# A change to a kernel

A Trainium2 kernel in Tile. Each change is traced through the code before it is run; then its result is given, and at the end why.

## The inputs

From the reference program:

~~~python
D_MODEL = 1024
BATCH = 1
SEQ = 256
DEPTH = 2
GRID_W = 64
CTX_LEN = 256
BLOCK_Q = 128
RET_CHUNK = 128
ROPE_THETA = 10000.0
EPS = 1e-6
RET_HEADS = 8
RET_HEAD_DIM = 64
GQA_HEADS = 8
GQA_KV_HEADS = 2
GQA_HEAD_DIM = 64
GQA_GROUP = GQA_HEADS // GQA_KV_HEADS
MLA_HEADS = 8
MLA_Q_RANK = 384
MLA_KV_RANK = 256
MLA_NOPE = 64
MLA_ROPE = 32
MLA_V = 64
FFN_DIM = 2816
N_EXPERTS = 8
TOP_K = 2
EXPERT_DIM = 3584
RET_W = RET_HEADS * RET_HEAD_DIM
GQA_QW = GQA_HEADS * GQA_HEAD_DIM
GQA_KW = GQA_KV_HEADS * GQA_HEAD_DIM
L0_WIDTHS = (RET_W, RET_W, RET_W, RET_W, GQA_QW, GQA_KW, GQA_KW)
L0_IN = sum(L0_WIDTHS)
L0_SPLITS = tuple(int(v) for v in np.cumsum(L0_WIDTHS)[:-1])
L1_WIDTHS = (MLA_Q_RANK, MLA_KV_RANK, MLA_ROPE)
L1_IN = sum(L1_WIDTHS)
L1_SPLITS = tuple(int(v) for v in np.cumsum(L1_WIDTHS)[:-1])
kernel_name = "hybrid_retention_gqa_mla_moe_dit"
~~~

The reference program's inputs, by name, type and shape:

~~~text
x: float32 [1, 256, 1024]
c: float32 [1, 1024]
ctx: float32 [1, 256, 1024]
c_ctx: float32 [1024]
l0_ada_w: float32 [1024, 6144]
l0_ada_b: float32 [6144]
l0_norm1_g: float32 [1024]
l0_norm2_g: float32 [1024]
l0_w_in: float32 [1024, 2816]
l0_ret_log_decay: float32 [2, 8]
l0_q_norm_g: float32 [64]
l0_k_norm_g: float32 [64]
l0_w_out: float32 [1024, 1024]
l0_ffn_w1: float32 [1024, 2816]
l0_ffn_w3: float32 [1024, 2816]
l0_ffn_w2: float32 [2816, 1024]
l1_ada_w: float32 [1024, 6144]
l1_ada_b: float32 [6144]
l1_norm1_g: float32 [1024]
l1_norm2_g: float32 [1024]
l1_w_in: float32 [1024, 672]
l1_q_lora_g: float32 [384]
l1_kv_lora_g: float32 [256]
l1_w_uq: float32 [384, 768]
l1_w_ukv: float32 [256, 1024]
l1_q_nope_g: float32 [64]
l1_q_rope_g: float32 [32]
l1_k_nope_g: float32 [64]
l1_k_rope_g: float32 [32]
l1_w_out: float32 [512, 1024]
l1_router: float32 [1024, 8]
l1_exp_w1: float32 [8, 1024, 3584]
l1_exp_w3: float32 [8, 1024, 3584]
l1_exp_w2: float32 [8, 3584, 1024]
~~~

## The kernel

This version passes the check below. Parts that the changes do not touch are left out, as marked.

~~~python
from contextlib import ExitStack
import concourse.bass as bass
import concourse.tile as tile
from concourse import mybir
from concourse.masks import make_identity
from concourse._compat import with_exitstack
F32 = mybir.dt.float32
F32R = mybir.dt.float32r
I32 = mybir.dt.int32
AF = mybir.ActivationFunctionType
ALU = mybir.AluOpType
AX = mybir.AxisListType
# ... lines 13 to 19 left out
NE = 8
NJ = ED // 512
CAP = 96
MAGIC = float(0x5F3759DF)
BANKS = {"mm": 2, "S": 2, "T": 2, "o": 1, "ada": 1}
class Split:
# ... lines 26 to 31 left out
    def L(self, k, cs):
        return self.part(self.ls, k, cs)
class SplitRow:
# ... lines 35 to 38 left out
    def L(self, k, cs):
        return self.l[:, k:k + 1].to_broadcast([P, cs.stop - cs.start])
@with_exitstack
def hybrid_kernel(ctx: ExitStack, tc: tile.TileContext, i, out):
# ... lines 43 to 48 left out
    units = ctx.enter_context(tc.tile_pool(name="units", bufs=2))
# ... lines 50 to 54 left out
    def psum(tag):
        return psp.tile([P, 512], F32, tag=tag, bufs=BANKS[tag], name=nm("ps"))
# ... lines 57 to 60 left out
    UR = (units, "uraw", 2)
    rings = {"raw": [UR] * 2, "H": [(units, "uH", 2)] * 2, "L": [(units, "uL", 2)] * 2}
    ringpos = {"raw": 0, "H": 0, "L": 0}
    def ring_tile(kind):
        pool, tag, n = rings[kind][ringpos[kind] % len(rings[kind])]
        ringpos[kind] += 1
        return pool.tile([P, 2048], F32 if kind == "raw" else F32R, tag=tag, bufs=n, name=nm(tag))
    def load_unit(src, shape):
        n = shape[0] * shape[1]
        t = ring_tile("raw")
        nc.sync.dma_start(v3(t[:, :n], shape[0]), src)
        return t
    def split_to(H, L, src, inorder=False):
        h = ACT.copy(H, src)
        l = DVE.tensor_sub(L, src, H.bitcast(F32))
# ... lines 76 to 78 left out
    def split_unit(src, shape):
        n = shape[0] * shape[1]
        raw = load_unit(src, shape)
        H, L = ring_tile("H"), ring_tile("L")
        split_to(H[:, :n], L[:, :n], raw[:, :n])
        return v3(H[:, :n], shape[0]), v3(L[:, :n], shape[0])
    def w_src(w, k0, kn, c0, cn):
        return w[k0 * P:(k0 + kn) * P, c0:c0 + cn].rearrange("(k p) c -> p k c", p=P)
    def tok(t):
        return slice(t * P, (t + 1) * P)
    def unit_rows(o, X, wh, wl, k0, kn, ktiles, ts_):
        for k in range(kn):
            mm(o, X.H(k0 + k, ts_), wh[:, k, :], k0 + k == 0, False)
            mm(o, X.L(k0 + k, ts_), wh[:, k, :], False, False)
        for k in range(kn):
            mm(o, X.H(k0 + k, ts_), wl[:, k, :], False, k0 + k == ktiles - 1)
    def rows_gemm(X, w, ktiles, c0, cn, toks, tags, kmax=4, w0=0):
        ps = {t: psum(tag) for t, tag in zip(toks, tags)}
        for k0 in range(0, ktiles, kmax):
            kn = min(kmax, ktiles - k0)
            wh, wl = split_unit(w_src(w, w0 + k0, kn, c0, cn), (kn, cn))
            for t in toks:
                unit_rows(ps[t][:, :cn], X, wh, wl, k0, kn, ktiles, tok(t))
# ... lines 102 to 114 left out
    def block_cols(o, wh, wl, bs, X, cs):
        for k in range(KD):
            mm(o, wh[:, k, bs], X.H(k, cs), k == 0, False)
            mm(o, wh[:, k, bs], X.L(k, cs), False, False)
        for k in range(KD):
            mm(o, wl[:, k, bs], X.H(k, cs), False, k == KD - 1)
    def interleave(*lists):
        todo = []
        for n, l in enumerate(lists):
            total, at = sum(c for c, _ in l), 0
            for c, f in l:
                todo.append(((at + c / 2) / total, n, f))
                at += c
        for _, _, f in sorted(todo, key=lambda x: x[:2]):
            f()
    def rstd(ms, n, scale=None):
# ... lines 131 to 134 left out
        if scale is None:
# ... lines 136 to 176 left out
    class Ada:
# ... lines 178 to 187 left out
        def step(self, n=1):
            for _ in range(n):
                if self.k == KD:
                    return
                raw = self.load(self.k)
                for j in range(4):
                    PE.matmul(self.ps[32 * j:32 * j + 32, :], sil[:, self.k, :], raw[:, 512 * j:512 * j + 512],
# ... lines 195 to 221 left out
    def gate_rows(row, j0, s, pool, tag, bufs=1):
# ... lines 223 to 233 left out
    def norm_rows(xr, pool, junk=None, tag="xn", act=()):
        ms = small.tile([P, 2], F32, tag="ms", name=nm("ms"))
        xn = []
        if not junk:
            both = pool.tile([P, 2, D], F32, tag=tag, bufs=1, name=nm("xn"))
        for t in range(2):
            o = pool.tile([P, D], F32, tag=junk, bufs=1, name=nm("xn")) if junk else both[:, t, :]
            ACT.activation(o, xr[:, t, :], AF.Square, scale=1.0 / 32.0, accum_out=ms[:, t:t + 1])
            xn.append(xr[:, t, :] if junk else o)
        rs = rstd(ms, 2)
        for t in range(2):
            if t in act:
                ACT.activation(xn[t], xr[:, t, :], AF.Identity, scale=rs[:, t:t + 1])
            else:
                DVE.tensor_scalar(xn[t], xr[:, t, :], rs[:, t:t + 1], None, op0=ALU.mult)
        return xn
    def mod_split(xn, s1, sh, s, pool, X, col0, hft="hf", kps=range(KD // 2)):
        for kp in kps:
            ps = psum("T")
            for kk in range(2):
                for t in range(2):
                    transpose(ps[:, kk * 256 + t * P:kk * 256 + (t + 1) * P], xn[t][:, tok(2 * kp + kk)])
            hf = pool.tile([P, 2, 256], F32, tag=hft, bufs=2, name=nm("hf"))
            for kk in range(2):
                k = 2 * kp + kk
                src = ps[:, kk * 256:kk * 256 + 256]
                if kk == 0 and sh is None:
# ... lines 261 to 263 left out
                else:
                    ACT.activation(hf[:, kk, :], src, AF.Identity, scale=s1[:, k, s:s + 1],
                                   bias=0.0 if sh is None else sh[:, k, s:s + 1])
            g, r = 2 * kp // X.per, 2 * kp % X.per
            split_to(X.hs[g][:, r:r + 2, col0:col0 + 256], X.ls[g][:, r:r + 2, col0:col0 + 256], hf)
    def softmax_rows(ps, nk, scale, pool, sums, col, bufs=3):
# ... lines 270 to 309 left out
    xp = ctx.enter_context(tc.tile_pool(name="xp", bufs=1))
# ... lines 311 to 313 left out
    X_TAGS = (("a0", "a2"), ("h0", "h1"))
    def x_tiles(n):
        return [xp.tile([P, 4, 512], F32R, tag=tg, name="x1" + tg) for tg in X_TAGS[n]]
    X = Split(*([t] for t in x_tiles(0)), 4)
    keep_rings = dict(rings)
    CB, H2, H3 = ((xp, t, 1) for t in ("xn", "h2", "h3"))
    rings["raw"] = [UR, UR, CB, H2, H3, UR, UR, H2]
# ... lines 321 to 323 left out
    def ada_loads(q):
        us = [ring_tile("raw") for _ in range(2)]
# ... lines 326 to 346 left out
    xnT = [xp.tile([P, 4, 512], F32, tag=tg, name="xnT" + tg) for tg in ("a1", "a3")]
# ... lines 348 to 354 left out
    def xn_T(s):
        for kp in range(KD // 2):
            ps = psum("S" if kp % 2 else "T")
# ... lines 358 to 364 left out
    ps_bq = {t: psum(tag) for t, tag in zip(TOK, ("mm", "mm", "S", "S"))}
    wbq = {}
    def bq_load(k):
        if k % 4 == 0:
            wbq["H", k // 4], wbq["L", k // 4] = ring_tile("H"), ring_tile("L")
        wbq[k] = lt.tile([P, 512], F32, tag="prob", bufs=4, name=nm("wbq"))
        nc.sync.dma_start(wbq[k], w_in[k * P:(k + 1) * P, 2048:2560])
    def bq_split(k):
        c = tok4(k)
        split_to(wbq["H", k // 4][:, c], wbq["L", k // 4][:, c], wbq[k])
# ... lines 375 to 379 left out
        split_to(X.H(k, slice(0, 512)), X.L(k, slice(0, 512)), hf)
    def tok4(k):
        return slice(512 * (k % 4), 512 * (k % 4) + 512)
    def bq_mm(k):
        H, L, c = wbq["H", k // 4], wbq["L", k // 4], tok4(k)
        for t in TOK:
            mm(ps_bq[t], X.H(k, tok(t)), H[:, c], k == 0, False)
            mm(ps_bq[t], X.L(k, tok(t)), H[:, c], False, False)
            mm(ps_bq[t], X.H(k, tok(t)), L[:, c], False, k == KD - 1)
    for q in range(5):
        if q < 4:
            for k in (2 * q, 2 * q + 1):
                bq_load(k)
            if q < 3:
                loads.append(ada_loads(q + 1))
            if q == 1:
                for l, t in zip((X.hs, X.ls), x_tiles(1)):
                    l.append(t)
# ... lines 398 to 405 left out
    rings["raw"], ringpos["raw"] = keep_rings["raw"], 0
    cb = xp.tile([P, 2048], F32, tag="xn", name="cb")
# ... lines 408 to 436 left out
    def pair_tile(t, name):
        if (name, t // 2) not in pairs_of:
            pairs_of[name, t // 2] = xp.tile([P, 2, D], F32R, tag=f"h{2 + t // 2}", name=nm(name))
# ... lines 440 to 470 left out
    cg = [xp.tile([P, 4, 512], F32R, tag=f"a{2 * n + 1}", name=f"cg{n}") for n in range(2)]
    gst, gqueue = {}, []
    def gqa_scores(t, hp):
# ... lines 474 to 476 left out
        for hf in range(2):
            ps = psum("S")
            for p in range(2):
                mm(ps[:, :nk], gq[t][:, 2 * hp + hf, :], gk[:, hp // 2, p, 512 - nk:512], p == 0, p == 1)
            sps.append(ps)
# ... lines 482 to 486 left out
        gqueue.append((t, hp, nk, pr))
    def gqa_attend():
        t, hp, nk, pr = gqueue.pop(0)
# ... lines 490 to 520 left out
    def rv_evac(u):
        def evac(t, ps):
# ... lines 523 to 530 left out
            for hf in range(2):
                h2 = slice(4 * u + hf, 4 * u + 4, 2)
                split_to(rv[t][:, h2, hf, :], rv[t][:, h2, 1 - hf, :], vc[:, hf::2, :])
        return evac
    def cols_chunks(w, c0, evacs):
        ws = []
        def chunk(b, n, st):
# ... lines 538 to 542 left out
            if n < 2:
                for k in range(4 * n, 4 * n + 4):
                    mm(ps, wh[:, k, tok(b)], X.H(k, slice(0, 512)), k == 0, False)
                    mm(ps, wh[:, k, tok(b)], X.L(k, slice(0, 512)), False, False)
# ... lines 547 to 551 left out
        for b in range(2):
            st = {}
            out.append([(1, lambda b=b, n=n, st=st: chunk(b, n, st)) for n in range(3)])
# ... lines 555 to 571 left out
    for t in (2, 3, 0, 1):
        for hp in range(4):
            if (t, hp) == (3, 0):
                heads.append((0.1, lambda: gqa_pre(0)))
            heads.append((1 if t < 2 else 0.5, lambda t=t, hp=hp: gqa_scores(t, hp)))
            if heads[1:]:
                heads.append((2 if t < 2 else 1, gqa_attend))
# ... lines 579 to 588 left out
    def ret_masks(hp):
        W = []
        for hf in range(2):
# ... lines 592 to 601 left out
            W.append(wf)
# ... lines 603 to 605 left out
    def ret_scores(hp, part):
        qs, ks, _ = PAIRS[part]
        sps = [psum("S"), psum("S")]
# ... lines 609 to 614 left out
        for hf in range(2):
# ... lines 616 to 623 left out
            sts.append(st)
# ... lines 625 to 659 left out
    def wo_load(ch, g):
        raw = ring_tile("raw")
        r3 = v3(raw[:, :], 4)
# ... lines 663 to 668 left out
        H, L = ring_tile("H"), ring_tile("L")
        split_to(H, L, raw)
        wun[ch, g] = v3(H[:, :], 4), v3(L[:, :], 4)
    WO_TAGS = {(0, 0): "mm", (0, 1): "mm", (0, 2): "ada", (0, 3): "S", (1, 0): "o", (1, 1): "S", (1, 2): "mm", (1, 3): "mm"}
    def wo_mm(ch, g, t):
        if (ch, g) not in wun:
# ... lines 675 to 677 left out
        H, L = cg if g else cr
        ps, (wh, wl) = wps[ch, t], wun[ch, g]
        for k in range(4):
            mm(ps, H[:, k, tok(t)], wh[:, k, :], g == 1 and k == 0, False)
            mm(ps, L[:, k, tok(t)], wh[:, k, :], False, False)
        for k in range(4):
            mm(ps, H[:, k, tok(t)], wl[:, k, :], False, g == 0 and k == 3)
    def ret_steps(hp):
        steps = [lambda: ret_scores(hp, "xx")]
        if hp:
            steps.append(lambda: ret_norm(hp - 1))
        steps += [lambda: ret_scores(hp, "xc"), lambda: ret_out(hp, "xx")]
        if hp:
            steps.append(lambda: ret_gate(hp - 1))
        if hp < 3:
            steps.append(lambda: rs.update({("W", hp + 1): ret_masks(hp + 1)}))
# ... lines 694 to 707 left out
    cr = [xp.tile([P, 4, 512], F32R, tag=f"a{n}", name=f"cr{n}") for n in (0, 2)]
# ... lines 709 to 733 left out
    hT = [xp.tile([P, 4, 512], F32R, tag=f"h{n}", name=f"h2{n}") for n in range(4)]
    X2 = Split(hT[:2], hT[2:], 4)
    xn = norm_rows(x_r, xp)
    for t in (2, 3):
        wo_mm(1, 1, t)
    for t in (2, 3):
        mod_split(xn, s2, sh2, 0, lt, X2, 0, kps=(2 * t - 4, 2 * t - 3))
        wo_end(1, t)
    l0.close()
    xq = ctx.enter_context(tc.tile_pool(name="xq", bufs=1))
# ... lines 744 to 748 left out
    xn = norm_rows(c_r, xp, tag="a0")
    mod_split(xn, s2, sh2, 1, ft, X, 256)
# ... lines 751 to 756 left out
    def ffn_act(p1, p3, b, cs):
# ... lines 758 to 761 left out
        split_to(A.H(b, cs), A.L(b, cs), a[:, :n])
    def ffn_pair(part, b0, cs):
        f0, nb, n = PARTS[part][0] + b0, min(2, PARTS[part][1] - b0), cs.stop - cs.start
        ws = [split_unit(w_src(i[w], 0, KD, f0 * P, nb * P), (KD, nb * P)) for w in ("l0_ffn_w1", "l0_ffn_w3")]
        for b in range(nb):
            pp = []
            for w in ws:
                ps = psum("mm")
                block_cols(ps[:, :n], *w, tok(b), X, cs)
                pp.append(ps)
            ffn_act(*pp, b0 + b, cs)
    def ffn_down(part, s):
        f0, nf = PARTS[part]
        for ch in range(2):
            for t, ps in rows_gemm(A, i["l0_ffn_w2"], nf, 512 * ch, 512, (2 * s, 2 * s + 1),
                                   ("S", "S") if ch == 0 else ("T", "T"), w0=f0).items():
                add_gated(ps, (g2x, g2c)[s], (x_r, c_r)[s], t % 2, 512 * ch, 512, ft)
    def new_A():
        aT = [xp.tile([P, 4, 512], F32R, tag=f"a{n}", name=nm(f"a{n}")) for n in range(4)]
        return Split(aT[:2], aT[2:], 4)
    for part in range(2):
# ... lines 783 to 798 left out
        for ch in range(2):
            for t, ps in rows_gemm(A, i["l0_ffn_w2"], nf, 512 * ch, 512, TOK, ("S", "S", "T", "T"), w0=f0).items():
# ... lines 801 to 805 left out
    def new_A1():
        t = [xp.tile([P, 8, 256], F32R, tag=f"a{n}", name=nm(f"a{n}")) for n in range(4)]
# ... lines 808 to 810 left out
    def blk(n, s=1):
# ... lines 812 to 816 left out
        half.append(ps)
# ... lines 818 to 833 left out
    h3x = [xq.tile([P, KD, 256], F32R, tag=f"xp{n}", name=f"h3x{n}") for n in range(2)]
# ... lines 835 to 838 left out
    rout = fa.tile([P, KD, NE], F32, tag="rout", name="rout")
# ... lines 840 to 845 left out
    mk = [xp.tile([96, 8, 256], F32, tag=f"a{2 * n}", name=f"mk{n}") if n == 0 else None for n in range(2)]
    mv = [xp.tile([P, 2, 2, 512], F32R, tag=f"a{2 * n + 1}", name=f"mv{n}") if n == 0 else None for n in range(2)]
    def lora_T(rows, n, gname, X):
        for b in range(n // P):
# ... lines 850 to 855 left out
            split_to(X.H(b, slice(0, 256)), X.L(b, slice(0, 256)), f)
    def lora(ps, n):
        ms = small.tile([P, 2], F32, tag="ms", name=nm("lms"))
        rows = []
        for t in range(2):
            r = ft.tile([P, 384], F32, tag="lr", bufs=2, name=nm("lr"))
            ACT.activation(r[:, :n], ps[t][:, :n], AF.Square, accum_out=ms[:, t:t + 1])
            rows.append(r)
# ... lines 864 to 897 left out
        for ch in range(2):
# ... lines 899 to 902 left out
    def kv_rows(pp, s, tt, kr_, rs2=None):
# ... lines 904 to 906 left out
        for ch in range(2):
            ACT.activation(s3[:, 4 * ch:4 * ch + 4, :], v3(pp[ch][:, :], 4)[:, :, :64], AF.Square, scale=0.125)
        DVE.reduce_sum(kss, s3, axis=AX.X)
        rs = rstd(kss, 8, 1.0 if rs2 is None else rs2[1][:, tt:tt + 1])
        ACT.copy(kr_[:, :, 64:], krr[:, 2 * s + tt, :].unsqueeze(1).to_broadcast([P, 8, 32]))
        for ch in range(2):
            hs = slice(4 * ch, 4 * ch + 4)
            u, rb = v3(pp[ch][:, :], 4)[:, :, :64], rs[:, hs].unsqueeze(2).to_broadcast([P, 4, 64])
            if rs2 is None:
# ... lines 916 to 918 left out
        for ch in range(2):
            u = v3(pp[ch][:, :], 4)[:, :, 64:]
            H, L = (v3(mv[s][:, p, tt, 256 * ch:256 * ch + 256], 4) for p in range(2))
            if rs2 is None:
                split_to(H, L, u)
            else:
                r = rs2[0][:, tt:tt + 1]
                ACT.activation(H, u, AF.Identity, scale=r)
                DVE.scalar_tensor_tensor(L, u, r, H.bitcast(F32), op0=ALU.mult, op1=ALU.subtract)
        return kr_
    def kv_T(kr_, s, tt):
        for ch in range(2):
# ... lines 931 to 936 left out
        for ch in range(2):
# ... lines 938 to 941 left out
        for ch in range(2):
# ... lines 943 to 949 left out
        for ch in range(2):
# ... lines 951 to 960 left out
        for ch in range(2):
# ... lines 962 to 965 left out
    def kr_tile(tag="gx", bufs=1):
        if tag == "xn":
            return v3(xp.tile([P, 2048], F32, tag=tag, name=nm("krx"))[:, :768], 8)
# ... lines 969 to 971 left out
    xn = norm_rows(x_r, xp)
    mod_split(xn, s1, sh1, 0, ft, X3, 0)
# ... lines 974 to 977 left out
    ps_k, ps_b = [psum("S") for _ in range(2)], psum("o")
    for k0 in (0, 4):
        ws = split_unit(w_src(w_in1, k0, 4, 384, 288), (4, 288))
        for t in range(2):
            unit_rows(ps_k[t][:, :288], X3, *ws, k0, 4, KD, tok(t))
        unit_rows(ps_b[:, :288], SHC, *ws, k0, 4, KD, tok(0))
# ... lines 984 to 996 left out
    pk = kv_mm(CK, 0, 0, ws, ("S", "S"))
    lora_T(rows_q, 384, "l1_q_lora_g", CQ)
    k0 = kv_rows(pk, 0, 0, kr_tile())
    pk = kv_mm(CK, 0, 1, ws, ("o", "ada"))
    blk(5)
    k1 = kv_rows(pk, 0, 1, kr_tile("xn"))
    ws = [split_unit(w_src(i["l1_w_uq"], 0, 3, 384 * ch, 384), (3, 384)) for ch in range(2)]
    blk(6)
    kv_T(k0, 0, 0)
    q0 = q_rows(q_mm(0, ws, ("S", "S")), 0)
    blk(7)
    kv_T(k1, 0, 1)
    mqt = xp.tile([96, 2, 4, 256], F32, tag="xn", name="mq")
# ... lines 1010 to 1013 left out
    h3c = [xp.tile([P, KD, 256], F32R, tag=f"h{n}", name=f"h3c{n}") for n in range(2)]
    C3 = Split(h3c[:1], h3c[1:], KD)
    rings["raw"] = [UR] * 2 + [(xq, "xp0", 1), (xq, "xp1", 1), (xp, "h2", 1)]
# ... lines 1017 to 1031 left out
    pc = rows_gemm(A, i["l0_ffn_w2"], nf, 512, 512, (2, 3), ("S", "S"), w0=f0)
# ... lines 1033 to 1037 left out
    for ch in range(2):
# ... lines 1039 to 1048 left out
    for t in range(2):
        r = ft.tile([P, 384], F32, tag="lr", bufs=2, name=nm("lr"))
        DVE.scalar_tensor_tensor(r[:, :256], ps_k[t][:, :256], rs[:, t:t + 1], cbias[:, :256], op0=ALU.mult, op1=ALU.add)
        rows.append(r)
# ... lines 1053 to 1064 left out
    mk[1] = xp.tile([96, 8, 256], F32, tag="a2", name="mk1")
    mv[1] = xp.tile([P, 2, 2, 512], F32R, tag="a3", name="mv1")
# ... lines 1067 to 1069 left out
    pk = [kv_mm(CK, 1, tt, ws, (("S", "S"), ("mm", "mm"))[tt]) for tt in range(2)]
# ... lines 1071 to 1076 left out
    kc.append(kv_rows(pk[1], 1, 1, kr_tile(), (rs2, rs2q)))
# ... lines 1078 to 1081 left out
    o12 = xp.tile([P, 2, 4, 256], F32R, tag="h3", name="o12")
    O = Split([o12[:, 0, :, :]], [o12[:, 1, :, :]], 4)
    xnL = res.tile([P, 2, D], F32R, tag="rc", name="xnL")
    xnH = xq.tile([P, 2, D], F32R, tag="xp0", name="xnH")
    routS = fa.tile([P, KD, NE], F32, tag="routS", name="routS")
    shR = fa.tile([P, NE], F32, tag="shR", name="shR")
    st = {}
    mqueue = []
    def mla_scores(t, h):
        if h % 2 == 0:
            st["sum", t, h // 2] = small.tile([P, 2], F32, tag="msum", name=nm("msum"))
        ps = psum("S")
        for s in range(2):
            mm(ps[:, 256 * s:256 * s + 256], mq[h // 4][:, h % 4, tok(t)], mk[s][:, h, :], True, True)
        mqueue.append(softmax_rows(ps, 512, 96.0 ** -0.5, lt, st["sum", t, h // 2], h % 2, 4))
    def mla_attend(t, hp, between):
        pr = [mqueue.pop(0) for _ in range(2)]
# ... lines 1099 to 1103 left out
        for half in range(2):
# ... lines 1105 to 1110 left out
            pts.append(pt)
            if between:
                between.pop(0)()
# ... lines 1114 to 1130 left out
    def w_out_gated(c):
        raw = load_unit(w_src(i["l1_w_out"], 0, 4, 512 * c, 512), (4, 512))
        for k in range(4):
            nc.gpsimd.tensor_mul(raw[:, 512 * k:512 * k + 512], raw[:, 512 * k:512 * k + 512], g1x[:, 512 * c:512 * c + 512])
        wo_raw.append(raw)
    def out_proj(t, hp):
        if "w" not in st:
            st["w"] = []
            for raw in wo_raw:
                H, L = ring_tile("H"), ring_tile("L")
                split_to(H, L, raw)
                st["w"].append((v3(H[:, :], 4), v3(L[:, :], 4)))
        if hp == 0:
            st["ops"] = [psum("mm") for _ in range(2)]
        for ch in range(2):
# ... lines 1146 to 1148 left out
            mm(ps, O.L(hp, tok(t)), wh[:, hp, :], False, False)
            mm(ps, O.H(hp, tok(t)), wl[:, hp, :], False, hp == 3)
    lg = const.tile([P, 2, NE], F32, tag="lg", name="lg")
    rank = const.tile([P, 2, NE], F32, tag="rank", name="rank")
    m1 = const.tile([P, 2, NE], F32, tag="m1", name="m1")
    m2 = const.tile([P, 2, NE], F32, tag="m2", name="m2")
    sel = const.tile([P, 2, NE], F32, tag="sel", name="sel")
    gat = const.tile([P, 2, NE], F32, tag="gat", name="gat")
    tri = const.tile([P, NE, NE], F32, tag="tri", name="tri")
    nc.sync.dma_start(tri, bass.AP(tensor=i["tri8"].tensor, offset=i["tri8"].offset, ap=[[0, P], [NE, NE], [1, NE]]))
# ... lines 1159 to 1167 left out
    pos = const.tile([P, 2, NE], F32, tag="pos", name="pos")
    zero = fa.tile([P, P], F32R, tag="zero", name="zero")
    ACT.activation(zero, ident, AF.Copy, scale=0.0)
    def route(t, also=lambda n: None):
        ms = small.tile([P, 2], F32, tag="ms2", name=nm("ms2"))
        for ch in range(2):
# ... lines 1174 to 1179 left out
        for ch in range(2):
# ... lines 1181 to 1187 left out
        lps = st["rt"][:, NE * t:NE * t + NE]
        for k in range(KD):
            mm(lps, tT[:, k, :], routS[:, k, :], k == 0, k == KD - 1)
        DVE.tensor_add(ms[:, 0:1], ms[:, 0:1], ms[:, 1:2])
        rs = rstd(ms[:, 0:1], 1)
        ACT.activation(xnH[:, t, :], x_r[:, t, :], AF.Identity, scale=rs)
        also(2)
        DVE.scalar_tensor_tensor(lg[:, t, :], lps, rs, shR, op0=ALU.mult, op1=ALU.add)
        gt = small.tile([P, NE, NE], F32, tag="rgt", bufs=1, name=nm("rgt"))
        eq = small.tile([P, NE, NE], F32, tag="req", bufs=1, name=nm("req"))
        lj = lg[:, t, :].unsqueeze(1).to_broadcast([P, NE, NE])
        le = lg[:, t, :].unsqueeze(2).to_broadcast([P, NE, NE])
        DVE.tensor_tensor(gt, lj, le, op=ALU.is_gt)
        DVE.tensor_tensor(eq, lj, le, op=ALU.is_equal)
        DVE.tensor_mul(eq, eq, tri)
        DVE.tensor_add(gt, gt, eq)
        DVE.reduce_sum(rank[:, t, :], gt, axis=AX.X)
        DVE.tensor_scalar(sel[:, t, :], rank[:, t, :], 1.5, None, op0=ALU.is_lt)
        st["rs", t] = rs
        pps = st["rt"][:, NE * (t + 2):NE * (t + 3)]
        tmp = const.tile([P, NE], F32, tag="rtmp", name=nm("rtmp"))
        DVE.tensor_scalar(tmp, sel[:, t, :], -4096.0, 4096.0, op0=ALU.mult, op1=ALU.add)
        also(3)
        for t_ in range(t + 1):
            mm(pps, trit[:, t - t_, :], sel[:, t_, :], t_ == 0, t_ == t)
        DVE.tensor_add(pos[:, t, :], tmp, pps)
        select(S0, 0, 0, t)
        also(4)
        if t == 0:
            xn_low(0)
    def select(S, half, e, t):
        ins = DVE.tensor_tensor(S[:, t, :, :], iota.unsqueeze(1).to_broadcast([P, 2, P]),
                                pos[:, t, e:e + 2].unsqueeze(2).to_broadcast([P, 2, P]), op=ALU.is_equal)
        if e:
            tc.keep_in_program_order(ins)
    def gather_mm(ps, S, kp, ts):
        for kk in range(2):
            o = ps[:, 256 * kk:256 * kk + 256]
            for t in ts:
                for x_ in (xnH, xnL):
                    mm(o, x_[:, t, tok(2 * kp + kk)], S[:, t, :, :].rearrange("p a b -> p (a b)"),
                       len(ts) == 2 and x_ is xnH and t == 0,
                       x_ is xnL and t == 1 and (kk == 1 or len(ts) == 2))
    first_ps = []
    def gather_first(kp, tag):
        ps = psum(tag)
        tc.keep_in_program_order(PE.matmul(ps, zero, zero[:, 0:1].to_broadcast([P, 512]), start=True, stop=False))
        gather_mm(ps, S0, kp, (0,))
        first_ps.append(ps)
    def xn_low(t):
        for c in range(0, D, 512):
            cs = slice(c, c + 512)
            tc.keep_in_program_order(DVE.scalar_tensor_tensor(
                xnL[:, t, cs], x_r[:, t, cs], st["rs", t], xnH[:, t, cs].bitcast(F32), op0=ALU.mult, op1=ALU.subtract))
    g1x = gate_rows(row1, 0, 0, fa, "gc")
    sh2 = mod_shift(mod_T(row1), 2, "sh2_1")
    S0 = modp.tile([P, 2, 2, P], F32R, tag="adab", name="S0")
    pairs = [(t, hp) for t in range(2) for hp in range(4)]
    ada2.step(2)
    for hf in range(2):
        mla_scores(0, hf)
    row2 = ada2.row()
    for n, (t, hp) in enumerate(pairs):
        nxt = [lambda q=q, hf=hf: mla_scores(q[0], 2 * q[1] + hf) for q in pairs[n + 1:n + 2] for hf in range(2)]
        mla_attend(t, hp, nxt)
        if n < 2:
            w_out_gated(n)
        if n == 1:
            s2 = mod_scale(mod_T(row2), 0, "l1_norm2_g", "s2_1")
            DVE.tensor_mul(routS, rout, s2[:, :, 0:1].to_broadcast([P, KD, NE]))
            lps = psum("ada")
            for k in range(KD):
                mm(lps[:, :NE], sh2[:, k, 0:1].to_broadcast([P, P]), rout[:, k, :], k == 0, k == KD - 1)
            ACT.copy(shR, lps[:, :NE])
        if n == 5:
            for q in range(4):
                out_proj(0, q)
            route(0)
        if n == 6:
            out_proj(1, 0)
        if n == 7:
            out_proj(1, 1)
# ... lines 1270 to 1275 stand in the diff
                9: [("L", 1, c) for c in range(4)]}
    gathers = {1: [(0, "S")], 2: [(1, "S")], 3: [(2, "o"), (3, "mm")]}
    def fill(n):
        for kp, tag in gathers.get(n, ()):
            gather_first(kp, tag)
        for p, u, c in quarters.get(n, ()):
            raw, H, L = first[u]
            cs = slice(512 * c, 512 * c + 512)
            if p == "H":
                ins = ACT.copy(H[:, cs], raw[:, cs])
            else:
                ins = DVE.tensor_sub(L[:, cs], raw[:, cs], H[:, cs].bitcast(F32))
            tc.keep_in_program_order(ins)
    fill(-1)
    route(1, fill)
# ... lines 1291 to 1299 stand in the diff
    def weights():
        for m, r in ((m1, 0.0), (m2, 1.0)):
            tc.keep_in_program_order(DVE.tensor_scalar(m, rank, r, None, op0=ALU.is_equal))
        v1 = const.tile([P, 2], F32, tag="v1", name="v1")
        v2 = const.tile([P, 2], F32, tag="v2", name="v2")
        tmp = const.tile([P, 2, NE], F32, tag="rtmp", name="rtmp2")
        DVE.tensor_mul(tmp, m1, lg)
        DVE.reduce_sum(v1, tmp, axis=AX.X)
        DVE.tensor_mul(tmp, m2, lg)
        DVE.reduce_sum(v2, tmp, axis=AX.X)
        DVE.tensor_sub(v2, v2, v1)
        e2 = const.tile([P, 2], F32, tag="e2", name="e2")
        ACT.activation(e2, v2, AF.Exp)
        wt1 = const.tile([P, 2], F32, tag="wt1", name="wt1")
        DVE.tensor_scalar(wt1, e2, 1.0, None, op0=ALU.add)
        DVE.reciprocal(wt1, wt1)
        DVE.tensor_mul(e2, e2, wt1)
        DVE.tensor_mul(gat, m1, wt1.unsqueeze(2).to_broadcast([P, 2, NE]))
        DVE.tensor_mul(tmp, m2, e2.unsqueeze(2).to_broadcast([P, 2, NE]))
        DVE.tensor_add(gat, gat, tmp)
    cmi = const.tile([P, 1], I32, tag="cmi", name="cmi")
    def count():
        ps = psum("ada")
        for t in range(2):
            tc.keep_in_program_order(PE.matmul(ps[:, :NE], trit[:, 1, :], sel[:, t, :], start=t == 0, stop=t == 1))
        cmax = const.tile([P, 1], F32, tag="cmax", name="cmax")
        tc.keep_in_program_order(DVE.reduce_max(cmax, ps[:, :NE], axis=AX.X))
        DVE.tensor_copy(cmi, cmax)
    def moe(half):
        if half:
# ... lines 1330 to 1342 stand in the diff
            tp = psum("T")
            for ee in range(2):
                for t in range(2):
                    transpose(tp[:, tok(2 * ee + t)], Ss[e][:, t, ee, :].bitcast(F32))
            for ee in range(2):
                s = mo.tile([P, 256], F32R, tag="ST", bufs=4, name=nm("ST"))
                ACT.copy(s, tp[:, 256 * ee:256 * ee + 256])
                STs[e + ee] = s
        def gather_step(e, kp, tag=None):
            if e == 0 and half == 0:
                ps = first_ps[kp]
                gather_mm(ps, Ss[e], kp, (1,))
            else:
                ps = psum(tag or ("ada", "o")[kp % 2])
                gather_mm(ps, Ss[e], kp, (0, 1))
            hf = hf_tile(kp, tag)
            for kk in range(2):
                k = 2 * kp + kk
                o = ps[:, 256 * kk:256 * kk + 256]
                if tag and kk:
                    DVE.tensor_scalar(hf[:, kk, :], o, s2[:, k, 0:1], sh2[:, k, 0:1], op0=ALU.mult, op1=ALU.add)
                else:
                    ACT.activation(hf[:, kk, :], o, AF.Identity, scale=s2[:, k, 0:1], bias=sh2[:, k, 0:1])
            def split(ee, pin=False):
                x_ = xe[e + ee]
                split_to(x_[:, 0, 2 * kp:2 * kp + 2, :], x_[:, 1, 2 * kp:2 * kp + 2, :], hf[:, :, tok(ee)], pin)
            split(0)
            if not tag:
                split(1)
            return split
        def hf_tile(kp, tag):
            if tag:
                if kp % 2 == 0:
                    spare.append(mo.tile([P, 2, 2, 256], F32, tag="aa", bufs=2, name=nm("mhf")))
                return spare[-1][:, kp % 2, :, :]
            return mo.tile([P, 2, 256], F32, tag="hf", name=nm("mhf"))
        spare, seconds = [], []
        def transposed(a):
            tp = psum("T")
            for b in range(4):
                transpose(tp[:, CAP * b:CAP * b + CAP], a[:CAP, tok(b)])
            if len(aas) < 2:
                aas.append(mo.tile([P, 2, 4, P], F32R, tag="aa", bufs=2, name=nm("aa")))
                ACT.activation(aas[-1][:, :, :, CAP:].rearrange("p a b c -> p (a b) c"),
                               ident[:, :P - CAP].unsqueeze(1).to_broadcast([P, 8, P - CAP]),
                               AF.Copy, scale=0.0)
            aa = aas[nth[0] % 2]
            nth[0] += 1
            split_to(aa[:, 0, :, :CAP], aa[:, 1, :, :CAP], v3(tp[:, :4 * CAP], 4))
            return aa
        def second(e, j, aa, yps, then=None):
            for u in range(2):
                if u and then:
                    then()
                r0 = (4 * j + 2 * u) * P
                wh, wl = split_unit(i["l1_exp_w2"][e, r0:r0 + 2 * P, :].rearrange("(k p) c -> p k c", p=P), (2, D))
                for ch in range(2):
                    cs = slice(512 * ch, 512 * ch + 512)
                    for k in range(2):
                        b = 2 * u + k
                        mm(yps[ch], aa[:, 0, b, :], wh[:, k, cs], j == 0 and b == 0, False)
                        mm(yps[ch], aa[:, 1, b, :], wh[:, k, cs], False, False)
                for ch in range(2):
                    cs = slice(512 * ch, 512 * ch + 512)
                    for k in range(2):
                        b = 2 * u + k
                        mm(yps[ch], aa[:, 0, b, :], wl[:, k, cs], False, j == NJ - 1 and b == 3)
        def second_last(e, j, aa, yps):
            y = mo.tile([P, 2, D], F32R, tag="y", name=nm("y"))
            for ch in range(2):
                cs = slice(512 * ch, 512 * ch + 512)
                for b0, n in ((0, 4),) if ch == 0 else ((0, 2), (2, 2)):
                    wh, wl = split_unit(w_src(i["l1_exp_w2"][e], 4 * j + b0, n, 512 * ch, 512), (n, 512))
                    for b in range(n):
                        mm(yps[ch], aa[:, 0, b0 + b, :], wh[:, b, :], False, False)
                        mm(yps[ch], aa[:, 1, b0 + b, :], wh[:, b, :], False, False)
                    for b in range(n):
                        mm(yps[ch], aa[:, 0, b0 + b, :], wl[:, b, :], False, b0 + b == 3)
                y_parts(yps, (ch,), y)
                scatter(e, y, (("o", "ada"), ("mm", "mm"))[ch], (ch,))
                for t in range(2):
                    nc.sync.dma_start(outv[:, t, cs], x_r[:, t, cs])
        def y_parts(yps, chs=(0, 1), y=None):
            if y is None:
                y = mo.tile([P, 2, D], F32R, tag="y", name=nm("y"))
            for ch in chs:
                cs = slice(512 * ch, 512 * ch + 512)
                g = mo.tile([P, 512], F32, tag="hf", name=nm("yg"))
# ... lines 1431 to 1439 stand in the diff
                    n += 1
                    l = STs[e][:, tok(t)]
                    mm(ps, l, y[:, 0, cs], True, False)
# ... lines 1443 to 1448 stand in the diff
            fill(5)
        for kp in range(KD // 2):
            seconds.append(gather_step(0, kp, ("ada", "o", "S", "S")[kp]))
# ... lines 1452 to 1458 stand in the diff
                XE = Split([x_[:, 0, :, :]], [x_[:, 1, :, :]], KD)
                pp = []
                for wi, w in enumerate((i["l1_exp_w1"], i["l1_exp_w3"])):
                    ps = psum("mm")
                    for k0 in (0, 4):
                        wh, wl = ready.pop(0) if ready else split_unit(w_src(w[e], k0, 4, 512 * j, 512), (4, 512))
                        unit_rows(ps, XE, wh, wl, k0, 4, KD, tok(0))
                        if seconds and wi == 1:
                            for _ in range(2):
# ... lines 1468 to 1477 stand in the diff
                            if 2 <= j < 6:
                                gather_step(e + 1, j - 2)
                            if j == 6:
                                gather_S(e + 1)
                    pp.append(ps)
                a = mo.tile([P, 512], F32, tag="a", name=nm("ma"))
                tc.keep_in_program_order(ACT.activation(a, pp[0], AF.Silu))
                DVE.tensor_mul(a, a, pp[1])
                if e == 0 and j == 0:
                    gather_S(0)
                if half == 0 and e == 0 and j == 1:
                    weights()
                    count()
                    for ch in range(2):
                        ps = psum("T")
                        mm(ps, ident[:, 64 + 32 * ch:65 + 32 * ch].to_broadcast([P, P]), row2, True, True)
                        g2[ch] = modp.tile([P, 512], F32, tag="adarow", bufs=2, name=nm("g2"))
                        ACT.copy(g2[ch], ps)
                end = (e, j) == (NE - 1, NJ - 1)
                if end:
                    aa = []
# ... lines 1499 to 1511 stand in the diff
        moe(1)
        with tc.If(cm > 2 * CAP):
            moe(2)
_INS = ["x", "c", "ctx", "c_ctx", "l0_ada_w", "l0_ada_b", "l0_norm1_g", "l0_norm2_g", "l0_w_in", "l0_ret_log_decay",
        "l0_q_norm_g", "l0_k_norm_g", "l0_w_out", "l0_ffn_w1", "l0_ffn_w3", "l0_ffn_w2",
        "l1_ada_w", "l1_ada_b", "l1_norm1_g", "l1_norm2_g", "l1_w_in", "l1_q_lora_g", "l1_kv_lora_g",
        "l1_w_uq", "l1_w_ukv", "l1_q_nope_g", "l1_q_rope_g", "l1_k_nope_g", "l1_k_rope_g", "l1_w_out",
        "l1_router", "l1_exp_w1", "l1_exp_w3", "l1_exp_w2"]
def _constants():
    import numpy as np
    def rope(rot):
        t = np.arange(NT)
        row, col = (t // 64).astype(np.float32), (t % 64).astype(np.float32)
        ax = rot // 2
        inv = np.float32(10000.0) ** (-np.arange(0, ax, 2, dtype=np.float32) / np.float32(ax))
        ang = np.concatenate([row[:, None] * inv, col[:, None] * inv], axis=-1)
        cos, sin = np.cos(ang), np.sin(ang)
        ce = np.repeat(cos, 2, axis=1)
        se = np.stack([-sin, sin], axis=-1).reshape(NT, rot)
        return np.stack([ce, se]).astype(np.float32).reshape(2, 2, P, rot).transpose(2, 1, 0, 3)
    dist = np.arange(384)[None, :] - 128 - np.arange(P)[:, None]
    bands = np.stack([dist, np.maximum(dist, 0), np.maximum(-dist, 0)], axis=1).astype(np.float32)
    tri8 = (np.arange(NE)[None, :] < np.arange(NE)[:, None]).astype(np.float32)
    tri128 = np.stack([np.arange(P)[:, None] < np.arange(P)[None, :], np.ones((P, P))], axis=1).astype(np.float32)
    return {"rope_b": rope(64), "rope_m": rope(32), "bands": bands, "tri8": tri8, "tri128": tri128,
            "iota": np.arange(256, dtype=np.float32)}
def kernel(**inputs):
    import numpy as _np
    import concourse.bacc as _bacc
    import concourse.tile as _tile
    from concourse import mybir as _mybir
    from concourse.bass_utils import run_bass_kernel_spmd as _run
    nc = _bacc.Bacc("TRN2", target_bir_lowering=False, num_devices=1)
    arrays, args = {}, {}
    consts = _constants()
    for name in _INS + list(consts):
        a = _np.ascontiguousarray(consts[name] if name in consts else inputs[name])
        arrays[f"in_{name}_dram"] = a
        args[name] = nc.dram_tensor(f"in_{name}_dram", a.shape, _mybir.dt.from_np(a.dtype), kind="ExternalInput").ap()
    out = nc.dram_tensor("out_0_dram", (1, NT, D), F32, kind="ExternalOutput").ap()
    with _tile.TileContext(nc) as tc:
        hybrid_kernel(tc, args, out)
    r = _run(nc, [arrays], core_ids=[0])
    return r.results[0]["out_0_dram"]
~~~

## The check

Each version is built for the chip and then run in the instruction-level simulator with its race detector on. The run must end, and the outputs must be finite and agree with the reference within bounds. A version can fail by a data race, a semaphore race, a deadlock, NaN or inf, wrong values, a read of memory that it has not written, or a refusal by the build. The simulator fills memory that was never written with NaN and refuses most reads of bytes that still belong to an earlier tile. Tile gives a tile its slot at its first write; tiles of one tag take their slots in the order in which the code first writes them, while other ready work may be reordered; a deadlock over slots is found when the kernel is built.

## Change 1, to the kernel above

~~~diff
--- before.py
+++ after.py
@@ -1270,6 +1270,9 @@
     out_proj(1, 2)
     out_proj(1, 3)
     rings["raw"], ringpos["raw"] = [UR] * 2, 0
+    rings["H"].append((xp, "h0", 1))
+    rings["L"].append((xp, "h1", 1))
+    ringpos["H"] = ringpos["L"] = 0
     first = [(load_unit(w_src(i["l1_exp_w1"][0], k0, 4, 0, 512), (4, 512)), ring_tile("H"), ring_tile("L")) for k0 in (0, 4)]
     quarters = {-1: [("H", 0, 0)], 0: [("L", 0, 0)], 1: [("H", 0, 1), ("H", 0, 2), ("H", 0, 3), ("H", 1, 0)],
                 2: [("H", 1, 1), ("H", 1, 2), ("H", 1, 3)], 3: [("L", 0, 1)], 5: [("L", 0, 2), ("L", 0, 3)],
@@ -1291,9 +1294,9 @@
     table(AF.Silu)
     l1.close()
     mo = ctx.enter_context(tc.tile_pool(name="mo", bufs=1))
-    steady = [UR] * 2 + [(xq, "xp1", 1)] + [(xp, t, 1) for t in ("h0", "h1", "h2", "a0", "a2", "xn")] + [(mo, "raw", 2)] * 2
+    steady = [UR] * 2 + [(xq, "xp1", 1)] + [(xp, t, 1) for t in ("h2", "a0", "a2", "xn")] + [(mo, "raw", 2)] * 2
     H3, Y = (xp, "h3", 1), (mo, "y", 1)
-    rings["raw"] = (steady + [H3, Y]) * 3 + steady + [H3] + steady * 80
+    rings["raw"] = (steady + [H3, Y]) * 3 + steady + [H3] + steady * 160
     ringpos["raw"] = 2
     outv = rows_view(out)
     g2 = {}
@@ -1330,13 +1333,14 @@
             slots(half)
         aas, nth = [], [0]
         STs, xe, Ss = {}, {}, {}
-        def gather_begin(e):
+        def gather_select(e):
             if e == 0 and half == 0:
                 Ss[e] = S0
             else:
                 Ss[e] = modp.tile([P, 2, 2, P], F32R, tag="adab", name=nm("S"))
                 for t in range(2):
                     select(Ss[e], half, e, t)
+        def gather_begin(e):
             for ee in range(2):
                 xe[e + ee] = xp.tile([P, 2, KD, P], F32R, tag=("a1", "a3", "h3")[(e + ee) % 3], name=nm("xe"))
         def gather_S(e):
@@ -1431,9 +1435,9 @@
                 DVE.tensor_mul(g, yps[ch], g2[ch])
                 split_to(y[:, 0, cs], y[:, 1, cs], g)
             return y
-        def scatter(e, y, tags=("o",), chs=(0, 1)):
+        def scatter(e, y, tags=("o",), chs=(0, 1), ts=(0, 1)):
             n = 0
-            for t in range(2):
+            for t in ts:
                 for ch in chs:
                     cs = slice(512 * ch, 512 * ch + 512)
                     ps = psum(tags[n % len(tags)])
@@ -1443,6 +1447,7 @@
                     mm(ps, l, y[:, 1, cs], False, True)
                     DVE.scalar_tensor_tensor(x_r[:, t, cs], ps, gat[:, t, e:e + 1], x_r[:, t, cs],
                                              op0=ALU.mult, op1=ALU.add)
+        gather_select(0)
         gather_begin(0)
         if half == 0:
             xn_low(1)
@@ -1452,7 +1457,7 @@
             if half == 0:
                 fill(6 + kp)
         ready = [(v3(H[:, :], 4), v3(L[:, :], 4)) for _, H, L in first] if half == 0 else []
-        pend, yst, yps = None, None, None
+        pend, yps, yrest, todo = None, {}, None, []
         for e in range(NE):
             for j in range(NJ):
                 x_ = xe[e]
@@ -1468,10 +1473,18 @@
                                 seconds.pop(0)(1, True)
                         if wi == 0 and k0 == 0:
                             if pend is not None:
-                                pend = (pend[0], pend[1], transposed(pend[2]), pend[3])
-                            if yst is not None and j == 1:
-                                scatter(*yst)
-                                yst = None
+                                pend = (pend[0], pend[1], transposed(pend[2]))
+                            if yrest is not None:
+                                y = y_parts(yps[yrest], (0,))
+                            if j > 1 and todo:
+                                ey, y, ch, t = todo.pop(0)
+                                scatter(ey, y, chs=(ch,), ts=(t,))
+                        if wi == 0 and k0 == 4 and yrest is not None:
+                            y_parts(yps.pop(yrest), (1,), y)
+                            todo = [(yrest, y, ch, t) for ch in range(2) for t in range(2)]
+                            yrest = None
+                        if wi == 0 and k0 == 4 and e % 2 == 0 and e < NE - 2 and j == 5:
+                            gather_select(e + 2)
                         if wi == 0 and k0 == 4 and e % 2 == 1 and e < NE - 1:
                             if j == 1:
                                 gather_begin(e + 1)
@@ -1499,13 +1512,14 @@
                     def then():
                         aa.append(transposed(a))
                 if pend is not None:
-                    second(*pend, then if end else None)
+                    pe = pend[0]
+                    if pend[1] == 0:
+                        yps[pe] = [psum("S"), psum("S")]
+                    second(*pend, yps[pe], then if end else None)
                     if pend[1] == NJ - 1:
-                        yst = (pend[0], y_parts(pend[3]))
-                if j == 0:
-                    yps = [psum("S"), psum("S")]
-                pend = (e, j, a, yps)
-        second_last(pend[0], pend[1], aa[0], pend[3])
+                        yrest = pe
+                pend = (e, j, a)
+        second_last(pend[0], pend[1], aa[0], yps[pend[0]])
     moe(0)
     cm = nc.values_load(cmi[0:1, 0:1], min_val=0, max_val=256)
     with tc.If(cm > CAP):
~~~

### Trace

1. The diff, hunk by hunk.
 - 1270: rings "H" and "L" each gain a third entry, `(xp, "h0", 1)` and `(xp, "h1", 1)`; both positions are reset to 0.
 - 1291: `steady` loses h0 and h1, and its tail repeats 160 times.
 - 1330: `gather_select` is split out of `gather_begin` (tag "adab").
 - 1431: `scatter` gains `ts`.
 - 1443: `gather_select(0)` is called before `gather_begin(0)`.
 - 1452: `yps` becomes a dict; `yst` becomes `yrest` and `todo`.
 - 1468: `y_parts` and `scatter` are spread over steps; `gather_select(e + 2)` is issued at even e, j == 5.
 - 1499: the PSUM "S" pair is taken when `pend[1] == 0`; `pend` is now a triple.

2. Does the H/L ring hand out a slot that is still wanted? With three entries and position 0, `first` takes H positions 0 and 1, both uH. The first `split_unit` in the MoE takes position 2, h0, then uH, uH, h0. L walks in step with uL, uL, h1, because every `split_unit` takes one of each. Each reuse of h0 is a new tile, whose first write waits for the release of its predecessor. That predecessor's matmuls are issued three units earlier, so the wait points backwards. `kind == "H"` gives F32R and 2048 columns, 8192 bytes, equal to the [P, 4, 512] and [P, 8, 256] tiles of that tag. The slot does not grow.

3. Who held h0 and h1 before? `h3c` in tags h0 and h1 serves the context path of layer 1, and its printed uses precede the append. Nothing printed after it writes those tags except the ring, and `steady` drops both, so raw and H no longer meet there. `keep_rings = dict(rings)` shares the list that is appended to, but only its "raw" entry is printed as read again. The append also runs once, outside `moe`. This place closes.

4. Raw ring count. `steady` has 2 + 1 + 4 + 2 = 9 entries. The list has 3 * 11 + 9 + 1 + 1440 = 1483. Position starts at 2. Half 0 loads 222 w1/w3 units, 55 * 2 w2 units and 3 in `second_last`: 335. Each later half loads 224 + 110 + 3 = 337. The highest total is 2 + 335 + 674 = 1011, below 1483, so no wrap returns to the H3 and Y entries.

5. Can H3 or Y raws collide with xe or y? Y stands at 10, 21 and 32; H3 at 9, 20, 31 and 42. With NJ = 3584 // 512 = 7, expert 0 loads 2 + 6 * 6 = 38 units, so expert 1 begins at position 40. Position 42 falls in (1, 0). `xe[2]`, tag h3, is first written by `gather_step(2, 0)` at (1, 2), later. `y` is first written at (1, 1), after position 32 in expert 0. Both orders of first write go forward.

6. Is the selection in "adab" overwritten too early? `gather_select(e + 2)` runs at e = 0, 2, 4, j = 5. The current pair's matrix is read by gather steps and by the transposes in `gather_S`. Those are issued at (e-1, 6) at the latest, or at (0, 0) for the first pair. So even with a single slot the old readers precede the new write, and the pinned DVE instruction waits only on earlier work. The consumers, `gather_step(e + 1)` from odd e at j = 2, come after it: S of 2 at (0, 5), read at (1, 2); S of 6 at (4, 5), read at (5, 2). In later halves `gather_select(0)` follows `slots(half)`, and it makes a new tile because `half` is nonzero. `pos` is not changed by any printed line inside the loop.

7. PSUM "S", two banks. At (0, 0) `pend` is None. At the end of (0, 1), `pend[1] == 0`, so `yps[0]` takes the pair; `second` then starts with `j == 0 and b == 0`. At (1, 0), `pend` is (0, 6); `second` finishes and `yrest` is 0. At (1, 1), `y_parts(yps[0], (0,))` reads bank 0 and `y_parts(yps.pop(0), (1,), y)` reads bank 1. Only at the end of (1, 1) does `yps[1]` take the pair. Does the new group's `first_mm` clear bits in a bank still being read? The Trainium skill's PSUM page says a first matmul clears the bits of its whole bank and that bank collisions are not arbitrated by the chip; here the new tile waits for the DVE multiply out of the old one, so neither arises. The gathers that took "S" for expert 0 are all issued before (0, 1) ends: the second splits read hf from SBUF.

8. Argument shapes: `second(*pend, yps[pe], then if end else None)` gives e, j, aa, yps, then. `pend[2]` was replaced by `transposed(pend[2])` at the start of the same iteration. On the last trip, (7, 6), `then` fills `aa[0]`, `pend` becomes (7, 6, a), and `yps[7]`, made at (7, 1), is never popped. `second_last` receives it. No missing key.

9. Deferred scatter. At (e+1, 1), `todo` gets (ch, t) = (0,0), (0,1), (1,0), (1,1). The pop test `j > 1` runs at j = 2, 3, 4, 5, so four pops empty it. Every quarter of `x_r` is added once. `y`, one slot, is next written at (e+2, 1), or in `second_last` after expert 6's four pops at (7, 2..5). The name `y` is bound at j == 1, k0 == 0 and used at k0 == 4 of the same j, with no pop between. `scatter(e, y, tags, chs)` in `second_last` still binds by position, and the default `ts` covers both tokens.

10. ST tiles, four slots, two per pair. Pair (4, 5) is written at (3, 6), reusing pair (0, 1). Expert 1's last scatter is at (2, 5). The delay still leaves the reads first. A later half starts on the slots of pair (4, 5), whose last scatter is at (6, 5).

11. Other shared slots: "o" has one bank, used by scatter at k0 == 0 and by the gather at k0 == 4 of the same step. Each is drained by an operation issued directly after it, before the next request. "hf" is shared by g and the gather output: g is at j = 1, the gathers at j = 2..5. `g2` and `gat` are filled at (0, 1), before (1, 1). DVE reads one PSUM operand in each multiply or accumulate.

12. Weighing: no step left a fault. The riskiest new access is the write of `yps[e]` at the end of (e, 1) into banks just read by the deferred `y_parts`; it closes because both `y_parts` calls stand under `wi == 0` of the same iteration, before `yps[pe] = [psum("S"), psum("S")]`. A pass is forecast.

Verdict before the run: it passes the check (chance of passing: 88 in 100).

### Result

The version passed the check. It also gave the right result on a Trainium2 chip.

## Why change 1 passed

A near version deadlocked:

~~~text
DeadlockException: Deadlock detected!
Tile h3_4462_24675 (needed by I-24676, InstDMACopy from kernel.py::71) is waiting for a slot of tag 'h3' of pool 'xp' (bufs=1); all of that tag's slots are held by xe_4253_23567.
Tile h0_4479_24762 (needed by I-24764, InstTensorCopy from kernel.py::74) is waiting for a slot of tag 'h0' of pool 'xp' (bufs=1); all of that tag's slots are held by h0_4466_24695.
Tile uraw_4511_24941 (needed by I-24942, InstDMACopy from kernel.py::71) is waiting for a slot of tag 'uraw' of pool 'units' (bufs=2); all of that tag's slots are held by uraw_4469_24712, uraw_4474_24741.
[cut]
~~~

From that version to this one:

~~~diff
--- before.py
+++ after.py
@@ -1297,5 +1297,5 @@
     steady = [UR] * 2 + [(xq, "xp1", 1)] + [(xp, t, 1) for t in ("h2", "a0", "a2", "xn")] + [(mo, "raw", 2)] * 2
     H3, Y = (xp, "h3", 1), (mo, "y", 1)
-    rings["raw"] = (steady + [H3, Y]) * 3 + steady + [H3] + steady * 80
+    rings["raw"] = (steady + [H3, Y]) * 3 + steady + [H3] + steady * 160
     ringpos["raw"] = 2
     outv = rows_view(out)
~~~

The easiest break is the raw ring wrapping back to its `H3` and `Y` entries. `ring_tile` takes entry `ringpos[kind] % len(rings[kind])`. Dropping h0 and h1 leaves `steady` with 9 entries, so `steady * 160` gives 33 + 9 + 1 + 1440 = 1483. Three halves end at 2 + 335 + 337 + 337 = 1011, so nothing wraps.

With `steady * 80` the list has 763 entries. Position 763 falls in `moe(2)`, which begins at 674, so `H3` returns at 772, 98 units in. Expert 0 takes 40 units there and expert 1 takes 42, so this is the first w2 unit of (2, 2). Tag h3 then holds `xe[2]`, still read through (2, 6), while the waiting w2 matmuls come earlier in the code, and the `uH` and `uL` slots of the next units that read `xe[2]` are first written only after this unit's. The message agrees: tile `h3_4462_24675`, an `InstDMACopy`, waits on `xe_4253_23567`; that this is `xe[2]` of `moe(2)` is likely. The h0 and uraw waits are likely its consequence.

The earlier passing kernel had 11 `steady` entries and 931 in all. It wrapped too, but `H3` first came back at 942, in (6, 3), after the last h3 expert, 5. The rule of one slot per tag with bufs=1 comes from the message; the counts come from the code.

The trace in hindsight. The forecast was right. Step 4 decided it, with step 5: 1483 entries against a top position of 1011, and early `H3` and `Y` uses that precede `xe[2]` and `y`. Recounted: 222 + 110 + 3 = 335, 224 + 110 + 3 = 337, position 42 in (1, 0); all agree. Step 4 did not note that 80 repeats would give 763. Step 12 named the `yps` banks as riskiest; the near run points to the ring instead. Step 3 speaks only of printed writers of h0 and h1, so it rested partly on left-out lines; the pass settles that doubt for this simulator run, and the chip result was right too.

To carry over. When a change shortens a list that a ring indexes modulo its length, recount every use over all passes, conditional ones included, and check which tile holds each slot that comes round again after a wrap.
